# A change to a kernel

A Trainium2 kernel in raw Bass. Each change is traced through the code before it is run; then its result is given, and at the end why.

## The inputs

From the reference program:

~~~python
D_MODEL = 1024
BATCH = 1
SEQ = 512
DEPTH = 2
HEAD_DIM = 64
D_MIX = D_MODEL
RWKV_HEADS = (3 * D_MIX) // (8 * HEAD_DIM)
D_RWKV = RWKV_HEADS * HEAD_DIM
ATTN_HEADS = (3 * D_MIX) // (8 * HEAD_DIM)
D_ATTN = ATTN_HEADS * HEAD_DIM
D_CONV = D_MIX - D_RWKV - D_ATTN
DECAY_LORA = 32
ICLR_LORA = 32
GATE_LORA = 64
CONV_WIDTH = 31
DILATED_PATTERNS = ((128, 1), (512, 4), (2048, 16))
ATTN_BLOCK = 128
D_FF = 2816
NORM_EPS = 1e-6
RWKV_GN_EPS = 64e-5
CONV_LN_EPS = 1e-5
D_SHIFT = 3 * D_RWKV + DECAY_LORA + ICLR_LORA + GATE_LORA
D_IN = D_SHIFT + 3 * D_ATTN + 2 * D_CONV
N_A = DEPTH // 2
N_B = DEPTH - N_A
MEM_LEN = 256
MEM_HEADS = 4
MEM_DH = D_MODEL // (2 * MEM_HEADS)
MEM_WIDTH = MEM_HEADS * MEM_DH
GLA_HEADS = 4
GLA_DV = D_MODEL // (2 * GLA_HEADS)
GLA_DK = GLA_DV // 2
GLA_QK = GLA_HEADS * GLA_DK
GLA_V = GLA_HEADS * GLA_DV
GLA_RANK = 16
GLA_TAU = 16.0
GLA_CHUNK = 64
NSA_HEADS = 8
NSA_GROUPS = 2
NSA_HPG = NSA_HEADS // NSA_GROUPS
CMP_BLOCK = 32
EPS = 1e-6
def setup_inputs(seed=0):
    out = dict(first_inputs(seed))
    for name, value in second_inputs(seed + 1).items():
        if name != "x":
            out[name + "_2"] = value
    return out
def setup_inputs(seed=0):
    import zlib
    import numpy as np
    out = dict(_drawn_inputs(seed))
    spreads = {}
    factors = {'rwkv_w2': 3.643,
     'rwkv_ln_b': 5.383,
     'attn_q_norm': 4.761,
     'attn_k_norm': 4.672,
     'conv_dw_b': 2.773,
     'conv_ln_b': 5.671,
     'g_mix_2': 4.487,
     'g_ffn_2': 3.788,
     'g_mem_2': 8.0,
     'conv_b_2': 8.0,
     'a_b_alpha_2': 8.0,
     'a_g_head_2': 8.0,
     'g_kv_2': 8.0,
     'pe_k_2': 8.0,
     'pe_v_2': 34.752,
     'g_final_2': 7.939}
    for name, (base, spread) in spreads.items():
        noise = np.random.default_rng([zlib.crc32(name.encode()), seed]).standard_normal(out[name].shape)
        drawn = base * np.exp(spread * noise) if base else spread * noise
        out[name] = __import__('jax').numpy.asarray(drawn.astype(out[name].dtype))
    for name, factor in factors.items():
        out[name] = (out[name] * factor).astype(out[name].dtype)
    return out
~~~

## The kernel

This version passes the check below. Parts that the changes do not touch are left out, as marked.

~~~python
import math
from contextlib import ExitStack, contextmanager
from dataclasses import dataclass
from typing import Any
import numpy as np
import concourse.bass as bass
from concourse import mybir
F32 = mybir.dt.float32
F32R = mybir.dt.float32r
ALU = mybir.AluOpType
ACT = mybir.ActivationFunctionType
AX = mybir.AxisListType
# ... lines 13 to 19 left out
HD = 64
# ... lines 21 to 23 left out
RW = 3
# ... lines 25 to 27 left out
CH = 64
NCH = T // CH
GC = 32
W_IN_ORDER = [9, 3, 0, 6, 4, 1, 7, 5, 2, 8, 21, 22, 13, 14, 15, 10, 11, 12, 19, 20, 16, 17, 18]
# ... lines 32 to 41 left out
    at, out = 0, {}
# ... lines 43 to 61 left out
    same = lambda n: (i[:, None] // n == i[None, :] // n).astype(np.float32)
# ... lines 63 to 69 left out
    row = lambda v: np.broadcast_to(np.asarray(v, np.float32)[None, :], (P, len(v)))
# ... lines 71 to 111 left out
def chunk(ap, i):
    if isinstance(i, int):
        return ap[:, i, :]
    return ap[:, bass.ds(i, 1), :].rearrange("p a t -> p (a t)")
# ... lines 116 to 145 left out
        first = 0 if self.next.source == "x" else 2
# ... lines 147 to 153 left out
class Core:
# ... lines 155 to 174 left out
        at = lambda name, shape, offset, dt=F32: nc.alloc_sbuf_tensor_at(name, shape, dt, offset=base + 4 * offset)
# ... lines 176 to 193 left out
        self.ring = at("ring", [P, 11 * T], self.AT_WORK + 42 * T)
# ... lines 195 to 199 left out
        self.banks = [ctx.enter_context(nc.psum_tensor(f"bank{i}", [P, T], F32)) for i in range(8)]
# ... lines 201 to 214 left out
        mem, first, n = where
# ... lines 216 to 249 left out
        at = j + first
        src = self.dram[name][at:at + 1, :, :] if isinstance(at, int) else self.dram[name][bass.ds(at, 1), :, :]
        return src.rearrange("a p c -> p (a c)")
    def chain(self, products, source, gain=None, at_start=(), prefetched=0):
        nc, banks, R = self.nc, self.banks, self.SLOTS
# ... lines 255 to 291 left out
        with self.phases.phase(*names) as (block, *sems):
# ... lines 293 to 338 left out
            def _(pe):
                for p in products:
                    hi, lo = self.sources(p.source)
                    ready = own["hid_ready"] if p.source == "hid" else src_ready
                    def tile(i, k, n, p=p, hi=hi, lo=lo, ready=ready):
# ... lines 344 to 348 left out
                        for s, (J, t, _) in enumerate(parts_of(p, i, k)):
                            pe.wait_ge(tile_split, J + 1)
                            bank = p.banks_of(banks, k)[s if p.kind == "gated" else 0]
                            for c in range(p.weights[2]):
# ... lines 353 to 356 left out
                                last = c == p.weights[2] - 1
# ... lines 358 to 424 left out
            def _(dve):
# ... lines 426 to 447 left out
                for p in products:
                    def body(i, k, n, p=p):
# ... lines 450 to 463 left out
                        made = p.makes_beside(i)
# ... lines 465 to 532 left out
        one = lambda mem, i: self.units(mem, i, 1)[:, 0, :]
# ... lines 534 to 536 left out
        nc, banks, x9 = self.nc, self.banks, self.pj(9)
        for cc, first in enumerate(PREPARED_AT):
# ... lines 539 to 564 left out
        nc, banks, x9, kappa = self.nc, self.banks, self.pj(9), math.exp(-0.5)
# ... lines 566 to 569 left out
        for cc, first in enumerate(PREPARED_AT):
# ... lines 571 to 595 left out
    def prepare_vectors(self, dve, own, p, i):
        v, prepared = self.nc.vector, own["prepared"]
        ends = self.small[:, 0:RW * NCH].rearrange("p (c n) -> p c n", c=RW)
        for cc, first in enumerate(PREPARED_AT):
# ... lines 600 to 605 left out
            if i == first + 2:
# ... lines 607 to 609 left out
                v.tensor_scalar(bonus, a, -1.0, self.p1("k_a", cc), ALU.add, ALU.mult).then_inc(prepared, 1)
                dve.wait_ge(prepared, base + 2)
                v.tensor_tensor(before, cum, sigw, ALU.subtract).then_inc(prepared, 1)
            if i == first + 3:
# ... lines 614 to 617 left out
                v.scalar_tensor_tensor(k, bonus, 1.0, k, ALU.add, ALU.mult).then_inc(prepared, 1)
# ... lines 619 to 621 left out
            if i == first + 4:
# ... lines 623 to 628 left out
                v.tensor_copy(ends[:, cc, :], sigw[:, CH - 1:T:CH]).then_inc(prepared, 1)
            if i == first + 5:
# ... lines 631 to 635 left out
                v.scalar_tensor_tensor(val, sums[1][:, :], -1.0 / HD, val, ALU.mult, ALU.add).then_inc(prepared, 1)
        if i == p.order.index(20) + 1:
            for c in range(CV):
                dve.wait_ge(own["conv_opened"], c + 1)
                dve.wait_ge(own["bank_free"], p.tiles + p.order.index(19 + c) + 1)
# ... lines 641 to 655 left out
        one, fresh = self.make_source(p)
# ... lines 657 to 661 left out
    def make_hi(self, act, own, p, c):
        one, fresh = self.make_source(p)
        hi, _ = self.sources(p.source)
        act.wait_ge(own["made_fresh"], p.made + c + 1)
# ... lines 666 to 670 left out
    def make_lo(self, dve, own, p, c):
        v = self.nc.vector
        one, fresh = self.make_source(p)
        hi, lo = self.sources(p.source)
        dve.wait_ge(own["made_hi"], p.made + c + 1)
        v.tensor_tensor(lo[:, c, :], fresh[:, c % 2, :], hi[:, c, :].bitcast(F32), ALU.subtract).then_inc(own["src_ready"], 1)
        if p.source == "mem":
# ... lines 678 to 681 left out
            else:
                dve.wait_ge(own["made_sum"], c)
                v.tensor_tensor(total, total, self.mem_temps[:, 2, :], ALU.add).then_inc(own["made_sum"], 1)
    def square_added(self, act, own, p, i, k):
        nc, at = self.nc, KD * p.adds
        if p.next_gain is not None:
            act.wait_ge(own["next_ready"], i + (at + 1))
            nc.scalar.activation(chunk(self.src_hi, i), self.temps[:, 4 + k % 2, :], ACT.Copy).then_inc(own["next_hi"], 1)
        act.wait_ge(own["bank_free"], i + (p.tiles + 1))
        nc.scalar.activation(self.temps[:, 3, :], chunk(self.x, i), ACT.Square).then_inc(own["x_squared"], 1)
    def add_residual(self, dve, own, p, i, k):
        v, at = self.nc.vector, KD * p.adds
        fresh, squared = self.temps[:, 4 + k % 2, :], self.temps[:, 3, :]
        dve.wait_ge(own["part_done"], i * p.h + (p.parts + p.h))
        v.scalar_tensor_tensor(chunk(self.x, i), p.banks_of(self.banks, k)[0], float(p.factor), chunk(self.x, i),
                               ALU.mult, ALU.add).then_inc(own["bank_free"], 1)
        if p.next_gain is not None:
            dve.wait_ge(own["bank_free"], i + (p.tiles + 1))
            v.tensor_scalar(fresh, chunk(self.x, i), column(p.next_gain, i), None, ALU.mult).then_inc(own["next_ready"], 1)
            dve.wait_ge(own["next_hi"], i + (at + 1))
            v.tensor_tensor(chunk(self.src_lo, i), fresh, chunk(self.src_hi, i).bitcast(F32), ALU.subtract).then_inc(own["src_ready"], 1)
# ... lines 703 to 705 left out
        else:
            dve.wait_ge(own["sum_done"], i + at)
            v.tensor_tensor(self.squares, self.squares, squared, ALU.add).then_inc(own["sum_done"], 1)
    def open_gate(self, act, own, p, i, k):
        nc, at = self.nc, KF * p.gates
        one, prod = self.temps[:, k % 2, :], self.temps[:, 4 + k % 2, :]
# ... lines 712 to 717 left out
        nc.scalar.activation(chunk(self.hid_hi, i), prod, ACT.Copy).then_inc(own["hid_hi_ready"], 1)
    def multiply_gate(self, dve, own, p, i, k):
        v, at, rstd = self.nc.vector, KF * p.gates, self.rstd_of(p)
        gate, prod, raw = self.temps[:, k % 2, :], self.temps[:, 4 + k % 2, :], self.gate_room[:, k % 2, :]
        bank, taps_done = p.banks_of(self.banks, k), own["taps_done"]
# ... lines 723 to 725 left out
        if p.taps is None:
            v.tensor_tensor(gate, bank[0], rstd, ALU.mult).then_inc(own["gate_ready"], 1)
            v.tensor_tensor(prod, bank[1], rstd, ALU.mult).then_inc(own["bank_free"], 1)
        else:
            v.tensor_tensor(raw[:, 2:T + 2], bank[0], rstd, ALU.mult).then_inc(taps_done, 1)
            v.tensor_tensor(prod, bank[1], rstd, ALU.mult).then_inc(own["bank_free"], 1)
# ... lines 732 to 734 left out
            v.scalar_tensor_tensor(gate, raw[:, 1:T + 1], column(p.taps[1], i), gate, ALU.mult, ALU.add).then_inc(taps_done, 1)
            dve.wait_ge(taps_done, 3 * i + 4)
            v.scalar_tensor_tensor(gate, raw[:, 2:T + 2], column(p.taps[2], i), gate, ALU.mult, ALU.add).then_inc(own["gate_ready"], 1)
# ... lines 738 to 741 left out
        v.tensor_tensor(chunk(self.hid_lo, i), prod, chunk(self.hid_hi, i).bitcast(F32), ALU.subtract).then_inc(own["hid_ready"], 1)
    def mixed_source(self):
        return self.hid_hi[:, 0:KD, :], self.hid_lo[:, 0:KD, :]
    def attention_pairs(self, pairs, scale, values=(), finish=False, ahead=None):
        nc, banks = self.nc, self.banks
# ... lines 747 to 752 left out
        rows = [slice(0, HD), slice(HD, P)]
# ... lines 754 to 761 left out
        with self.phases.phase(*names) as (block, *sems):
            own = dict(zip(names, sems))
# ... lines 764 to 772 left out
            def _(pe):
                for g, (src, _) in enumerate(values):
                    for j in range(NT):
                        mm = nc.tensor.transpose(banks[4 + g][:, j * P:(j + 1) * P], src[:, j * P:(j + 1) * P], self.c("ident", P))
                    mm.then_inc(value_turned, 1)
                for s in range(n + 3):
# ... lines 779 to 794 left out
                    if s >= 3:
# ... lines 796 to 808 left out
                        for j in range(i + 1):
                            for e in range(2):
                                mm = nc.tensor.matmul(out[rows[e], i * P:(i + 1) * P], pairs[c]["sets"][b]["v"](j, e), ET[:, u % 2, e, j * P:(j + 1) * P],
                                                      start=(before is None and u == first_of[c] and j == 0),
                                                      stop=(u == last_of[c] and j == i), skip_group_check=True)
                        mm.then_inc(weighed, 1)
                    if 2 <= s <= n + 1:
# ... lines 816 to 818 left out
                        for e in range(2):
# ... lines 820 to 822 left out
                            for a in range(0, keys[u], P):
                                mm = nc.tensor.transpose(banks[4 + e][:, a:a + P], SE[:, u % 4, e, a:a + P], self.c("ident", P))
                            mm.then_inc(turned, 1)
            @block.scalar
            def _(act):
                if finish:
# ... lines 829 to 832 left out
                for s in range(n + 2):
# ... lines 834 to 849 left out
                    if finish:
                        self.finish_activations(act, own, s, n)
            @block.gpsimd
            def _(pool):
                for u in range(n):
                    c, i, b = units[u]
                    pool.wait_ge(inverted, (2 if pairs[c].get("gates") is not None else 1) * (u + 1))
# ... lines 857 to 859 left out
            def _(dve):
                v = nc.vector
                made_bias = 0
                def make_bias(c):
                    nonlocal made_bias
                    for to, dist, slope, rest in pairs[c]["make_bias"]:
                        v.scalar_tensor_tensor(to, dist, slope, rest, ALU.mult, ALU.add).then_inc(bias_ready, 1)
                        made_bias += 1
                def invert(u):
# ... lines 869 to 871 left out
                    gates = pairs[c].get("gates")
                    v.reciprocal(r, den[:, 2 * u:2 * u + 2]).then_inc(inverted, 1)
                    if gates is not None:
                        dve.wait_ge(inverted, 2 * u + 1)
                        v.tensor_tensor(r, r, gates(i, b), ALU.mult).then_inc(inverted, 1)
                    dve.wait_ge(inverted, (1 if gates is None else 2) * (u + 1))
# ... lines 878 to 883 left out
                for s in range(n + 3):
                    if s < n:
# ... lines 886 to 888 left out
                        for e in range(2):
# ... lines 890 to 893 left out
                            v.tensor_tensor_reduce(
                                out=SE[:, s % 4, e, 0:keys[s]], in0=score_bank(s, e)[:, 0:keys[s]],
                                in1=pairs[c]["bias"][e][:, T - keys[s]:T],
                                scale=-scale, scalar=-NEG_ROW, op0=ALU.add, op1=ALU.min,
# ... lines 898 to 904 left out
                        if u % 2:
                            dve.wait_ge(turned, 2 * u + 2)
                            if u >= 2:
                                dve.wait_ge(weighed, u - 1)
                            v.tensor_copy(ET[:, u % 2, 1, 0:keys[u]], banks[5][:, 0:keys[u]]).then_inc(copied_v, 1)
                    if s >= 3 and s - 3 == last_of[units[s - 3][0]]:
                        c = units[s - 3][0]
                        dve.wait_ge(weighed, s - 2)
                        v.tensor_copy(pairs[c]["out"], banks[6 + c % 2][:, :]).then_inc(out_done, 1)
                    if finish:
                        self.finish_vectors(dve, own, s)
    def p1(self, name, at=0, n=1):
        a = PC1[name] + at
# ... lines 918 to 927 stand in the diff
        three = lambda mem, i: [unit(mem, i + cc) for cc in range(RW)]
        Fr, Fk, Fv = ([self.pj(at + cc) for cc in range(RW)] for at in (0, 3, 6))
        Fa, Fb = ([self.prepared_memory(cc)[which] for cc in range(RW)] for which in (0, 1))
        V, A, B, K = (three("arena", at) for at in (0, 3, 9, 12))
        L, LT, L2, KA = (three("arena", at) for at in (18, 21, 24, 30))
        L2T, IT = three("h", 0), [unit("h", 3), unit("h", 4), self.pj(22)]
        O32, O64, G = three("ring", 0), [unit("ring", 3), unit("ring", 4), self.pj(9)], three("arena", 6)
        RK, MT = three("arena", 27), [self.mix[:, 3, :], self.mix[:, 4, :], unit("arena", 33)]
        N = self.units("arena", 15, 3)
        states_behind = lambda cc: self.arena[:, (15 + cc) * T - CH:(16 + cc) * T - CH]
        y, sq, _ = self.output_memory()
        ends = self.small[:, 0:RW * NCH].rearrange("p (c n) -> p c n", c=RW)
        rows = [slice(0, HD), slice(HD, P)]
        chunk = lambda u, c: u[:, c * CH:(c + 1) * CH]
# ... lines 942 to 956 stand in the diff
        with self.phases.phase(*names) as (block, multiplied, kept_v, kept_a, stepped_0, stepped_1, added_0, added_1, ends_scaled, term_ready, added,
                                           y_ready, squared, var_sum):
            stepped, added_to = (stepped_0, stepped_1), (added_0, added_1)
            @block.gpsimd
            def _(pool):
# ... lines 962 to 996 stand in the diff
                    for cc in range(RW):
                        mm = nc.tensor.matmul(scan_banks[e][rows[e], cc * CH:(cc + 1) * CH], chunk(MT[cc], c)[rows[e], :],
                                              N[rows[e], cc, (c - 1) * CH:c * CH], start=(cc == 0), stop=(cc == RW - 1), skip_group_check=True)
# ... lines 1000 to 1099 stand in the diff
                        pe.wait_ge(y_ready, RW)
                    nc.tensor.matmul(self.output_banks()[cc][:, :], self.c("head", P), sq[:, cc, :], start=True, stop=True).then_inc(var_sum, 1)
            @block.scalar
            def _(act):
                term = 0
                def keep(name, to):
                    nonlocal term
# ... lines 1107 to 1126 stand in the diff
                keep("w", L2T)
                keep("n2", [N[:, cc, :] for cc in range(RW)])
                assert term >= len(taps)
                for cc in range(RW):
                    act.wait_ge(y_ready, cc + 1)
                    nc.scalar.activation(sq[:, cc, :], y[:, cc, :], ACT.Square).then_inc(squared, 1)
            @block.vector
            def _(dve):
                v = nc.vector
                def masked(name, to, which):
                    for cc in range(RW):
                        dve.wait_ge(multiplied, made(name, cc))
                        v.tensor_tensor(chunks(to[cc]), chunks(bank_of[name, cc][:, :]), mask(which), ALU.mult).then_inc(kept_v, 1)
                def increased(name, to, old, ready):
                    for cc in range(RW):
                        dve.wait_ge(multiplied, made(name, cc))
                        if ready is not None:
                            dve.wait_ge(kept_v, in_v(ready, cc))
# ... lines 1145 to 1174 stand in the diff
                        dve.wait_ge(stepped[e], c)
                        if c == 1:
                            dve.wait_ge(kept_a, in_a("n2", RW - 1))
                        to = N[rows[e], :, c * CH:(c + 1) * CH]
                        v.tensor_tensor(to, to, scan_banks[e][rows[e], 0:RW * CH].rearrange("p (c f) -> p c f", c=RW), ALU.add).then_inc(added_to[e], 1)
                for cc in range(RW):
                    dve.wait_ge(multiplied, made("y3", cc))
                    v.tensor_copy(y[:, cc, :], bank_of["y3", cc][:, :]).then_inc(y_ready, 1)
    def dilated_attention(self, ahead):
        vt = self.units("arena", 15, 3).rearrange("p u t -> p (u t)").rearrange("p (n f) -> p n f", f=AT * P)
        bias = self.units("arena", 6, 6)
        pairs = []
        for c in range(AT):
            values = lambda j, e, c=c: vt[:, j, c * P + e * HD:c * P + (e + 1) * HD]
            heads = [2 * c, 2 * c + 1]
            pairs.append(dict(q=self.pj(10 + c), sets=[dict(k=self.pj(13 + c), v=values)], bias=[bias[:, h, :] for h in heads],
                              make_bias=[(bias[:, h, :], self.c("dist", T), -8.0 * dilated_slopes()[h], self.c("log_count", T)) for h in heads],
                              out=self.mix[:, RW + c, :]))
        self.attention_pairs(pairs, HD ** -0.5, values=[(self.pj(16 + c), vt[:, :, c * P:(c + 1) * P]) for c in range(AT)], finish=True, ahead=ahead)
# ... lines 1194 to 1198 left out
    def output_banks(self):
        return self.banks[2], self.banks[3], self.banks[7]
# ... lines 1201 to 1204 left out
    def finish_sums(self, pe, own, s):
        nc, bank = self.nc, self.banks[7]
        _, acc, _ = self.conv_memory()
        if s == 1:
            pe.wait_ge(own["y_logged"], 3)
            for c in range(CV):
                mm = nc.tensor.matmul(bank[:, :], self.c("ones", P), acc[:, c, :], start=(c == 0), stop=(c == CV - 1))
            mm.then_inc(own["conv_mean"], 1)
        if s == 3:
            for c in range(CV):
                pe.wait_ge(own["conv_squared"], c + 1)
                mm = nc.tensor.matmul(bank[:, :], self.c("ones", P), self.units("h", c, 1)[:, 0, :], start=(c == 0), stop=(c == CV - 1))
            mm.then_inc(own["conv_var"], 1)
    def finish_logs(self, act, own):
        _, _, rs = self.output_memory()
        for cc in range(RW):
            self.nc.scalar.activation(rs[:, cc, :], self.output_banks()[cc][:, :], ACT.Ln, bias=self.c("eps_gn"), scale=1.0 / HD).then_inc(own["y_logged"], 1)
    def finish_activations(self, act, own, s, n):
        nc = self.nc
        _, acc, _ = self.conv_memory()
        _, _, rs = self.output_memory()
# ... lines 1226 to 1243 left out
    def finish_vectors(self, dve, own, s):
        v, y_scaled = self.nc.vector, own["y_scaled"]
        _, acc, _ = self.conv_memory()
        y, _, rs = self.output_memory()
        conv_rs = self.units("h", 3, 1)[:, 0, :]
        if s == 1:
            dve.wait_ge(own["conv_mean"], 1)
            for c in range(CV):
                v.scalar_tensor_tensor(acc[:, c, :], self.banks[7][:, :], -1.0 / (CV * P), acc[:, c, :], ALU.mult, ALU.add).then_inc(own["conv_centred"], 1)
        if s in (5, 6, 7):
# ... lines 1254 to 1258 left out
            v.scalar_tensor_tensor(y[:, cc, :], y[:, cc, :], self.p1("ln_b", cc), bonus, ALU.add, ALU.add).then_inc(y_scaled, 1)
# ... lines 1260 to 1278 left out
    def conv_sums(self, pool, taps, term_ready, added):
        _, acc, slots = self.conv_memory()
        for k, (j, c) in enumerate(taps):
# ... lines 1282 to 1285 left out
            else:
                if k >= CV:
                    pool.wait_ge(added, k - CV + 1)
                self.nc.gpsimd.tensor_tensor(acc[:, c, late:], acc[:, c, late:], slots[k % 4][:, 0:T - late], ALU.add).then_inc(added, 1)
# ... lines 1290 to 1292 left out
    def layer_products(self, layer):
# ... lines 1294 to 1296 left out
        w_in = projected(("w_in", layer * M_IN, KD), M_IN, "x", self.proj[:, :, 1:T + 1], beside=[self.masks_load()],
                         order=W_IN_ORDER, heads=True)
# ... lines 1299 to 1304 left out
    def p2(self, name, at=0, n=1):
# ... lines 1306 to 1308 left out
        at = 19 * (T + 1)
        kv = self.big[:, at:at + 8 * MEM_T].rearrange("p (n t) -> p n t", t=MEM_T)
        self.mk, self.memory_values = kv[:, 0:4, :], kv[:, 4:8, :]
        self.mv = self.units("ring", 9, 2)
        return projected(("w_mem", layer * KD, KD), KD, "mem", kv, n=MEM_T, gain=self.p2("g_mem", layer * KD, KD))
    def memory_attention(self, first, done, gla=False, nsa=False, ahead=None):
        nc, banks, scale = self.nc, self.banks, P ** -0.5
# ... lines 1316 to 1322 left out
        with self.phases.phase(*names) as (block, *sems):
            own = dict(zip(names, sems))
# ... lines 1325 to 1351 left out
                                    mm = nc.tensor.transpose(banks[6 + g][:, at:at + P], self.memory_values[:, c, j * P:(j + 1) * P], self.c("ident", P))
# ... lines 1353 to 1377 left out
                            mm = nc.tensor.transpose(banks[2][:, j * P:(j + 1) * P], SE[:, u % 4, j * P:(j + 1) * P], self.c("ident", P))
# ... lines 1379 to 1445 left out
    def decay_activations(self, act, own, p, i):
        nc = self.nc
        z, low, mag, cum, ein, eout, _ = self.decay_memory(0)
        for cc, first in enumerate(DECAYED_AT):
# ... lines 1450 to 1458 left out
        if i == DECAYED_AT[1] + 2:
            for h in range(4):
                act.wait_ge(own["bank_free"], p.tiles + p.order.index(8 + h) + 1)
                nc.scalar.activation(self.pj(8 + h), self.pj(8 + h), ACT.Silu)
    def decay_vectors(self, dve, own, p, i):
        v = self.nc.vector
        ends = self.small[:, 0:2 * NGC].rearrange("p (c n) -> p c n", c=2)
        chunks = lambda u: u.rearrange("p (c t) -> p c t", t=GC)
        for cc, first in enumerate(DECAYED_AT):
            z, low, mag, cum, ein, eout, kt = self.decay_memory(cc)
            q, k = self.pj(cc), self.pj(2 + cc)
            if i == first:
# ... lines 1471 to 1473 left out
                v.tensor_scalar(z, self.banks[2 + cc][:, :], self.p2("b_alpha", cc), None, ALU.add).then_inc(own["z_ready"], 1)
# ... lines 1475 to 1491 left out
    def gla_units(self):
        flat = lambda w, f: self.units(*w).rearrange("p u t -> p (u t)").rearrange("p (n f) -> p n f", f=f)
        S = self.units("arena", 20, 8).rearrange("p u t -> p (u t)").rearrange("p (c n f) -> p c n f", c=2, f=P)
# ... lines 1495 to 1498 left out
        at = (2 * (c // 4 % 2) + cc) * P
        return self.banks[4 + c % 4][:, at:at + P]
    def gla_products(self, pe, own, s):
        nc, banks = self.nc, self.banks
        Kh, Vt, S, A = self.gla_units()
        _, sq, _ = self.gla_room()
        rows = [slice(0, HD), slice(HD, P)]
# ... lines 1506 to 1509 left out
                    mm = nc.tensor.transpose(tile(banks[4 + cc], i), tile(self.decay_memory(cc)[6], i), self.c("ident", P))
# ... lines 1511 to 1517 left out
                    mm = nc.tensor.transpose(tile(banks[4 + h], i), tile(self.pj(4 + h), i), self.c("ident", P))
# ... lines 1519 to 1559 left out
        nc, banks = self.nc, self.banks
        Kh, Vt, _, _ = self.gla_units()
# ... lines 1562 to 1581 left out
    def gla_vectors(self, dve, own, s):
        v, banks = self.nc.vector, self.banks
        Kh, Vt, S, A = self.gla_units()
        o, _, _ = self.gla_room()
# ... lines 1586 to 1616 left out
        o, _, rs = self.gla_room()
# ... lines 1618 to 1630 left out
        at = 10 * (T + 1)
# ... lines 1632 to 1657 left out
        both = [self.units("arena", at, 2).rearrange("p u t -> p (u t)").rearrange("p (c i e w) -> p c i e w", c=4, i=NT, e=2) for at in (28, 30)]
# ... lines 1659 to 1663 left out
    def nsa_sums(self, pe, own, s):
        nc, banks, GB, W = self.nc, self.banks, 2 * NCMP, GC
# ... lines 1666 to 1668 left out
                mm = nc.tensor.transpose(banks[4][:, i * 24:(i + 1) * 24], self.pj(8)[0:24, i * P:(i + 1) * P], self.c("ident", 24, 24))
# ... lines 1670 to 1685 left out
                mm = nc.tensor.transpose(banks[6 + n][:, m * GB:(m + 1) * GB], ge[:, m * P:(m + 1) * P], self.c("ident", GB, GB))
# ... lines 1687 to 1707 left out
        if s in (16, 17):
            S = self.weights_memory()[1]
# ... lines 1710 to 1712 left out
                    mm = nc.tensor.transpose(banks[4 + c][0:2 * W, i * P:(i + 1) * P], S[:, c, i].rearrange("p e w -> p (e w)"), self.c("ident", P))
                mm.then_inc(own["weights_turned"], 1)
    def nsa_activations(self, act, own, s):
        nc, banks = self.nc, self.banks
# ... lines 1717 to 1724 left out
        if s in (13, 14):
            S = self.weights_memory()[1]
            half = S[:, 2 * (s - 13):2 * (s - 12)].rearrange("p c i e w -> p (c i e) w")
# ... lines 1728 to 1734 left out
        v, banks, chain, cmp_chain, W = self.nc.vector, self.banks, own["chain"], own["cmp_chain"], GC
        kv = self.nsa_places()[0]
        bias, S, top, den, rec = self.weights_memory()
# ... lines 1738 to 1855 left out
        core = Core(nc, ctx, dram)
# ... lines 1857 to 1859 left out
        core.chain([gate, down, w_in], source="x", gain=p2("norm_ffn1", 0))
# ... lines 1861 to 1882 left out
    two = lambda v: np.concatenate([v, v]).reshape(P, 1)
# ... lines 1884 to 1890 left out
        par1.append(np.concatenate(cols, axis=1))
# ... lines 1892 to 1940 left out
~~~

## The check

Each version is built for the chip and then run in the instruction-level simulator with its race detector on. The run must end, and the outputs must be finite and agree with the reference within bounds. A version can fail by a data race, a semaphore race, a deadlock, NaN or inf, wrong values, a read of memory that it has not written, or a refusal by the build. The simulator fills memory that was never written with NaN and refuses most reads of bytes that still belong to an earlier tile. The race detector takes semaphore waits and drains, with what follows from them, as order. Queue order serves between TensorE's matmuls and transposes, except in the row-tile case below; on another engine it does not order a compute instruction's write after an earlier compute instruction's read, whatever the distance. It also counts as data races, when nothing orders them, two engines on one PSUM bank and 32-partition quadrant, reads included; two matmuls from different row tiles of one tiling mode into one bank and quadrant; and two Pool instructions in which different Q7 cores both read or both write the same 16 partitions, the cores being counted from each operand's start partition. A wait on an engine's compute instruction covers its earlier compute instructions. Most reads of SBUF or PSUM bytes last written under another tensor's name are refused, padding included.

## Change 1, to the kernel above

~~~diff
--- before.py
+++ after.py
@@ -918,10 +918,11 @@
         return self.par1[:, a:a + n]
     def pj(self, c):
         return self.proj[:, c, 1:T + 1]
-    RWKV_PRODUCTS = ("lt", "l", "v", "a", "sq2", "sq2t", "ka", "up1", "sq4", "sq4t", "mv", "up2", "sq8", "g", "up3", "rk", "turn", "c1",
-                     "b", "up4", "up4t", "k", "c2", "up5", "n1", "u", "w", "q", "mt", "n2", "y1", "y2", "y3")
-    RWKV_VECTOR = ("lt", "l", "started", "o32", "o64", "ka", "up1", "up2", "g", "up3", "rk", "up4", "up4t", "up5", "q", "mt")
-    RWKV_SCALAR = ("v", "a", "sq2", "sq2t", "sq4", "sq4t", "mv", "sq8", "turn", "c1", "b", "k", "c2", "u", "w", "n2")
+    RWKV_STAGES = (("lt", "v"), ("l", "ka"), ("a", "rk"), ("g", "sq2"), (None, "sq2t"), ("mv", "sq4"), (None, "up1"), ("b", "sq4t"), (None, "up2"),
+                   (None, "sq8"), (None, "up3"), ("c1", None), ("turn", "k"), ("up4t", "up4"), ("c2", None), ("up5", None), (None, "u"), ("q", "w"),
+                   ("mt", "n1"), ("n2", "y1"), ("y2", None), (None, "y3"))
+    RWKV_VECTOR = ("lt", "l", "o32", "o64", "started", "ka", "rk", "g", "up1", "up2", "up3", "up4", "up4t", "up5", "q", "mt")
+    RWKV_SCALAR = ("v", "a", "sq2", "sq2t", "mv", "sq4", "b", "sq4t", "sq8", "c1", "turn", "k", "c2", "u", "w", "n2")
     def rwkv_chunks(self):
         nc, banks = self.nc, self.banks
         unit = lambda mem, i: self.units(mem, i, 1)[:, 0, :]
@@ -942,15 +943,26 @@
         chunks = lambda u: u.rearrange("p (c t) -> p c t", t=CH)
         mask = lambda name: self.c(name, CH).unsqueeze(1).to_broadcast([P, NCH, CH])
         end = lambda cc: ends[:, cc, :].unsqueeze(2).to_broadcast([P, NCH, CH])
-        made = lambda name, cc: RW * self.RWKV_PRODUCTS.index(name) + cc + 1
-        in_v = lambda name, cc: RW * self.RWKV_VECTOR.index(name) + cc + 1
+        made_at, order = {}, []
+        for cross, straight in self.RWKV_STAGES:
+            for cc in range(RW):
+                for name in (cross, straight):
+                    if name is not None:
+                        made_at[name, cc] = len(made_at) + 1
+                        if name not in ("n2", "y2", "y3"):
+                            order.append((name, cc))
+        made = lambda name, cc: made_at[name, cc]
+        kept_first = self.RWKV_VECTOR.index("up4")
+        in_v = lambda name, cc: (RW * kept_first + 2 * cc + 1 + (name == "up4t") if name in ("up4", "up4t")
+                                 else RW * self.RWKV_VECTOR.index(name) + cc + 1)
         in_a = lambda name, cc: RW * self.RWKV_SCALAR.index(name) + cc + 1
-        ring = [(name, cc) for name in self.RWKV_PRODUCTS if name not in ("l", "n1", "n2", "y1", "y2", "y3") for cc in range(RW)]
-        bank_of = {at: banks[i % 5] for i, at in enumerate(ring)}
+        ring = [banks[i] for i in (5, 4, 2, 3, 7, 0, 1, 6)]
+        bank_of = {at: ring[i % 8] for i, at in enumerate(order)}
         for cc in range(RW):
-            for name in ("l", "n1", "n2", "y1", "y2", "y3"):
-                bank_of[name, cc] = banks[5 + cc]
-        scan_banks = [banks[(len(ring) + e) % 5] for e in range(2)]
+            bank_of["n2", cc] = bank_of["n1", cc]
+            bank_of["y2", cc] = bank_of["y3", cc] = bank_of["y1", cc]
+        scan_banks = [bank_of["mt", 1], bank_of["mt", 2]]
+        assert not any(bank_of["y1", cc] is bank for cc in range(RW) for bank in self.output_banks())
         taps = [(j, c) for j in reversed(range(TAPS)) for c in range(CV)]
         names = ("multiplied", "kept_v", "kept_a", "stepped_0", "stepped_1", "added_0", "added_1", "ends_scaled", "term_ready", "added",
                  "y_ready", "squared", "var_sum")
@@ -962,35 +974,31 @@
                 self.conv_sums(pool, taps, term_ready, added)
             @block.tensor
             def _(pe):
-                behind = None
-                def half(at, lhs, rhs, e, c):
-                    first = at[0] not in ("n2", "y2", "y3")
-                    r = rhs[rows[e], :] if rhs.shape[1] == CH else chunk(rhs, c)[rows[e], :]
-                    return nc.tensor.matmul(chunk(bank_of[at], c)[rows[e], :], chunk(lhs, c)[rows[e], :], r,
-                                            start=first and c == 0, stop=(c == NCH - 1), skip_group_check=True)
-                def product(name, cc, lhs, rhs, skip=0):
+                behind = ()
+                def rows_of(work, r, c):
+                    (name, cc), lhs, rhs, cross, skip = work
+                    to = rhs[rows[r], :] if rhs.shape[1] == CH else chunk(rhs, c)[rows[r], :]
+                    return nc.tensor.matmul(chunk(bank_of[name, cc], c)[rows[r ^ cross], :], chunk(lhs, c)[rows[r], :], to,
+                                            start=c == 0 and name not in ("n2", "y2", "y3"), stop=(c == NCH - 1), skip_group_check=True)
+                def stage(cc, cross=None, straight=None, skip=0):
                     nonlocal behind
-                    at = (name, cc)
-                    if at in ring and ring.index(at) >= 5:
-                        last = ring[ring.index(at) - 5]
-                        if last[0] in self.RWKV_SCALAR:
-                            pe.wait_ge(kept_a, in_a(*last))
-                        else:
-                            pe.wait_ge(kept_v, in_v(*last))
+                    works = [((w[0], cc), w[1], w[2], crossed, skip) for w, crossed in ((cross, 1), (straight, 0)) if w is not None]
+                    for at, _, _, _, _ in works:
+                        if at in order and order.index(at) >= 8:
+                            name, n = order[order.index(at) - 8]
+                            if name in self.RWKV_SCALAR:
+                                pe.wait_ge(kept_a, in_a(name, n))
+                            else:
+                                pe.wait_ge(kept_v, in_v("o64" if name == "l" else name, n))
+                    last = {}
                     for c in range(NCH):
-                        if c >= skip:
-                            half(at, lhs, rhs, 0, c)
-                        if behind is not None and c >= behind[3]:
-                            mm = half(*behind[0:3], 1, c)
-                    if behind is not None:
-                        mm.then_inc(multiplied, 1)
-                    behind = (at, lhs, rhs, skip)
-                def finish():
-                    nonlocal behind
-                    for c in range(behind[3], NCH):
-                        mm = half(*behind[0:3], 1, c)
-                    mm.then_inc(multiplied, 1)
-                    behind = None
+                        for r, some in ((0, works), (1, behind)):
+                            for work in some:
+                                if c >= work[4]:
+                                    last[work[0]] = rows_of(work, r, c)
+                    for work in behind:
+                        last[work[0]].then_inc(multiplied, 1)
+                    behind = works
                 def step(e, c):
                     if c > 1:
                         pe.wait_ge(added_to[e], c - 1)
@@ -1000,100 +1008,76 @@
                     mm.then_inc(stepped[e], 1)
                 ident = self.c("ident2", CH)
                 for cc in range(RW):
-                    product("lt", cc, Fb[cc], Fa[cc])
-                for cc in range(RW):
-                    product("l", cc, Fa[cc], Fb[cc])
-                for cc in range(RW):
-                    product("v", cc, Fv[cc], ident)
-                for cc in range(RW):
-                    product("a", cc, Fa[cc], ident)
+                    stage(cc, cross=("lt", Fb[cc], Fa[cc]), straight=("v", Fv[cc], ident))
+                for cc in range(RW):
+                    stage(cc, cross=("l", Fa[cc], Fb[cc]), straight=("ka", Fk[cc], Fa[cc]))
+                for cc in range(RW):
+                    stage(cc, cross=("a", Fa[cc], ident), straight=("rk", Fk[cc], Fr[cc]))
                 for cc in range(RW):
                     pe.wait_ge(kept_v, in_v("l", cc))
-                    product("sq2", cc, LT[cc], L[cc])
-                for cc in range(RW):
-                    product("sq2t", cc, L[cc], LT[cc])
-                for cc in range(RW):
-                    product("ka", cc, Fk[cc], Fa[cc])
-                for cc in range(RW):
-                    pe.wait_ge(kept_a, in_a("sq2", cc))
+                    stage(cc, cross=("g", Fb[cc], Fr[cc]), straight=("sq2", LT[cc], L[cc]))
+                for cc in range(RW):
+                    stage(cc, straight=("sq2t", L[cc], LT[cc]))
+                for cc in range(RW):
+                    pe.wait_ge(kept_a, in_a("sq2t", cc))
+                    pe.wait_ge(kept_v, in_v("ka", cc))
+                    stage(cc, cross=("mv", KA[cc], V[cc]), straight=("sq4", L2T[cc], L2[cc]))
+                for cc in range(RW):
                     pe.wait_ge(kept_v, in_v("started", cc))
-                    product("up1", cc, L2[cc], IT[cc])
-                for cc in range(RW):
-                    pe.wait_ge(kept_a, in_a("sq2t", cc))
-                    product("sq4", cc, L2T[cc], L2[cc])
-                for cc in range(RW):
-                    product("sq4t", cc, L2[cc], L2T[cc])
-                for cc in range(RW):
-                    pe.wait_ge(kept_v, in_v("ka", cc))
-                    product("mv", cc, KA[cc], V[cc])
+                    stage(cc, straight=("up1", L2[cc], IT[cc]))
+                for cc in range(RW):
+                    pe.wait_ge(ends_scaled, cc + 1)
+                    stage(cc, cross=("b", Fb[cc], ident), straight=("sq4t", L2[cc], L2T[cc]))
                 for cc in range(RW):
                     pe.wait_ge(kept_a, in_a("sq4", cc))
                     pe.wait_ge(kept_v, in_v("up1", cc))
-                    product("up2", cc, L[cc], IT[cc])
+                    stage(cc, straight=("up2", L[cc], IT[cc]))
                 for cc in range(RW):
                     pe.wait_ge(kept_a, in_a("sq4t", cc))
-                    product("sq8", cc, LT[cc], L[cc])
-                for cc in range(RW):
-                    product("g", cc, Fb[cc], Fr[cc])
+                    stage(cc, straight=("sq8", LT[cc], L[cc]))
                 for cc in range(RW):
                     pe.wait_ge(kept_a, in_a("sq8", cc))
                     pe.wait_ge(kept_v, in_v("up2", cc))
-                    product("up3", cc, L2[cc], IT[cc])
-                for cc in range(RW):
-                    product("rk", cc, Fk[cc], Fr[cc])
+                    stage(cc, straight=("up3", L2[cc], IT[cc]))
                 for cc in range(RW):
                     pe.wait_ge(kept_v, in_v("up3", cc))
-                    product("turn", cc, IT[cc], ident)
-                for cc in range(RW):
-                    product("c1", cc, O32[cc], IT[cc])
-                for cc in range(RW):
-                    pe.wait_ge(ends_scaled, RW + 2 * cc + 1)
-                    product("b", cc, Fb[cc], ident)
-                for cc in range(RW):
-                    pe.wait_ge(kept_a, in_a("c1", cc))
-                    product("up4", cc, L[cc], L2T[cc])
-                for cc in range(RW):
-                    product("up4t", cc, L2T[cc], L[cc])
-                for cc in range(RW):
-                    pe.wait_ge(ends_scaled, RW + 2 * cc + 2)
-                    product("k", cc, Fk[cc], ident)
+                    stage(cc, cross=("c1", O32[cc], IT[cc]))
+                for cc in range(RW):
+                    pe.wait_ge(ends_scaled, 2 * RW + cc + 1)
+                    stage(cc, cross=("turn", IT[cc], ident), straight=("k", Fk[cc], ident))
+                for cc in range(RW):
+                    pe.wait_ge(kept_a, in_a("turn", cc))
+                    stage(cc, cross=("up4t", L2T[cc], L[cc]), straight=("up4", L[cc], L2T[cc]))
                 for cc in range(RW):
                     pe.wait_ge(kept_v, in_v("up4t", cc))
-                    product("c2", cc, O64[cc], IT[cc])
+                    stage(cc, cross=("c2", O64[cc], IT[cc]))
                 for cc in range(RW):
                     pe.wait_ge(kept_a, in_a("c2", cc))
-                    product("up5", cc, LT[cc], L2[cc])
-                for cc in range(RW):
-                    product("n1", cc, K[cc], V[cc])
+                    stage(cc, cross=("up5", LT[cc], L2[cc]))
                 for cc in range(RW):
                     pe.wait_ge(kept_v, in_v("up5", cc))
-                    product("u", cc, IT[cc], A[cc])
-                for cc in range(RW):
-                    product("w", cc, IT[cc], KA[cc])
+                    stage(cc, straight=("u", IT[cc], A[cc]))
                 for cc in range(RW):
                     pe.wait_ge(kept_a, in_a("u", cc))
-                    product("q", cc, L[cc], G[cc])
-                for cc in range(RW):
-                    product("mt", cc, L[cc], B[cc])
+                    stage(cc, cross=("q", L[cc], G[cc]), straight=("w", IT[cc], KA[cc]))
+                for cc in range(RW):
+                    stage(cc, cross=("mt", L[cc], B[cc]), straight=("n1", K[cc], V[cc]))
                 for cc in range(RW):
                     pe.wait_ge(kept_a, in_a("w", cc))
-                    product("n2", cc, B[cc], L2T[cc])
-                pe.wait_ge(kept_a, in_a("n2", 0))
-                product("y1", 0, V[0], RK[0])
+                    stage(cc, cross=("n2", B[cc], L2T[cc]), straight=("y1", V[cc], RK[cc]))
+                stage(0, cross=("y2", L2T[0], G[0]))
                 pe.wait_ge(kept_v, in_v("mt", RW - 1))
                 pe.wait_ge(kept_a, in_a("n2", RW - 1))
                 for c in range(1, NCH - 1):
                     for e in range(2):
                         step(e, c)
-                    if c <= 2:
-                        product("y1", c, V[c], RK[c])
-                    elif c <= 5:
-                        product("y2", c - 3, L2T[c - 3], G[c - 3])
+                    if c < RW:
+                        stage(c, cross=("y2", L2T[c], G[c]))
                 for e in range(2):
                     pe.wait_ge(added_to[e], NCH - 2)
                 for cc in range(RW):
-                    product("y3", cc, states_behind(cc), Fr[cc], skip=1)
-                finish()
+                    stage(cc, straight=("y3", states_behind(cc), Fr[cc]), skip=1)
+                stage(RW)
                 for cc in range(RW):
                     pe.wait_ge(squared, cc + 1)
                     if cc == RW - 1:
@@ -1107,20 +1091,20 @@
                     for cc in range(RW):
                         act.wait_ge(multiplied, made(name, cc))
                         nc.scalar.activation(to[cc], bank_of[name, cc][:, :], ACT.Copy).then_inc(kept_a, 1)
-                    more = dict(sq2t=6, mv=4, sq8=8, b=6, c2=6, w=6, n2=8).get(name, 2)
+                    more = dict(sq2=2, sq4=2, b=6, sq8=6, c1=2, u=2, n2=8).get(name, 4)
                     self.conv_terms(act, taps, term, more, term_ready, added)
                     term += more
                 keep("v", V)
                 keep("a", A)
                 keep("sq2", L2)
                 keep("sq2t", L2T)
+                keep("mv", KA)
                 keep("sq4", L)
+                keep("b", B)
                 keep("sq4t", LT)
-                keep("mv", KA)
                 keep("sq8", L2)
+                keep("c1", L)
                 keep("turn", L2T)
-                keep("c1", L)
-                keep("b", B)
                 keep("k", K)
                 keep("c2", L2)
                 keep("u", L)
@@ -1145,30 +1129,32 @@
                         v.tensor_tensor(to[cc], old[cc], bank_of[name, cc][:, :], ALU.add).then_inc(kept_v, 1)
                 masked("lt", LT, "m16T")
                 masked("l", L, "m16")
+                masked("l", O32, "m32")
+                masked("l", O64, "m64")
                 for cc in range(RW):
                     dve.wait_ge(kept_v, in_v("lt", cc))
                     v.tensor_tensor(chunks(IT[cc]), chunks(LT[cc]), mask("ident2"), ALU.add).then_inc(kept_v, 1)
-                masked("l", O32, "m32")
-                masked("l", O64, "m64")
                 masked("ka", KA, "strictT")
+                masked("rk", RK, "inclT")
+                masked("g", G, "inclT")
+                for cc in range(RW):
+                    v.tensor_tensor(chunks(Fb[cc]), chunks(Fb[cc]), end(cc), ALU.mult).then_inc(ends_scaled, 1)
                 increased("up1", IT, IT, "started")
                 for cc in range(RW):
                     v.tensor_tensor(chunks(MT[cc]), mask("ident2"), end(cc), ALU.mult).then_inc(ends_scaled, 1)
+                for cc in range(RW):
+                    v.tensor_tensor(chunks(Fk[cc]), chunks(Fk[cc]), end(cc), ALU.mult).then_inc(ends_scaled, 1)
                 increased("up2", IT, IT, "up1")
-                masked("g", G, "inclT")
                 increased("up3", IT, IT, "up2")
-                masked("rk", RK, "inclT")
-                for cc in range(RW):
-                    v.tensor_tensor(chunks(Fb[cc]), chunks(Fb[cc]), end(cc), ALU.mult).then_inc(ends_scaled, 1)
-                    v.tensor_tensor(chunks(Fk[cc]), chunks(Fk[cc]), end(cc), ALU.mult).then_inc(ends_scaled, 1)
                 for cc in range(RW):
                     dve.wait_ge(kept_a, in_a("turn", cc))
                     dve.wait_ge(multiplied, made("up4", cc))
                     v.tensor_tensor(LT[cc], L2T[cc], bank_of["up4", cc][:, :], ALU.add).then_inc(kept_v, 1)
-                increased("up4t", IT, IT, "up3")
+                    dve.wait_ge(kept_v, in_v("up3", cc))
+                    v.tensor_tensor(IT[cc], IT[cc], bank_of["up4t", cc][:, :], ALU.add).then_inc(kept_v, 1)
                 increased("up5", IT, IT, "up4t")
                 increased("q", Fr, Fr, None)
-                dve.wait_ge(ends_scaled, RW)
+                dve.wait_ge(ends_scaled, 2 * RW)
                 increased("mt", MT, MT, None)
                 for c in range(1, NCH - 1):
                     for e in range(2):
~~~

### Trace

1. Hunks in order.
- Name tuples: `RWKV_STAGES` pairs a cross and a straight product; the DVE and ACT orders change.
- Numbering: `made`, `in_v`, an eight-bank ring (5,4,2,3,7,0,1,6), and shared banks for n1/n2 and y1/y2/y3.
- PE: `rows_of` sends rows[r] to rows[r ^ cross]. `stage` runs r=0 of new works and r=1 of `behind`.
- PE calls are regrouped, with new `ends_scaled` thresholds.
- ACT: keep order and conv term counts change.
- DVE: masks, end scalings and the up4/up4t interleave move.

2. DVE counts. Code order is lt, l, o32, o64, started, ka, rk, g, up1, up2, up3, then per cc up4 and up4t, then up5, q, mt. This matches the tuple. `in_v("up4t",cc)` = 3·11+2cc+2 = 35, 37, 39, and up5 starts at 3·13+1 = 40. `made("up4",cc)` exceeds `made("up4t",cc)`, so waiting for up4 also covers the up4t bank that DVE reads next. The counts agree.

3. `ends_scaled`: Fb gives 1..3, MT 4..6, Fk 7..9. b waits cc+1, k waits 6+cc+1, mt on DVE waits 6. Fb is scaled after `masked("g")` has waited for every g, its last unscaled reader; Fk is scaled after rk. These orders hold.

4. Do head halves match? Parity 0 means unswapped. LT, L, O32, O64, A and G become 1; V, KA, RK, K stay 0. mv crosses (0 to 1); L2, L2T, IT are 1; b gives B=1. c1 and turn cross 1 to 0, up4 straight stays 0 (LT=0), and up4t crosses 0 to 1, matching IT. c2 crosses to 0, up5 crosses back to 1. u gives L=1, w gives 1, q and mt cross to 0 where Fr and MT are. n1 (0), n2 (1 crossed to 0), y1 (0), y2 (crossed to 0) and y3 (0) agree. Values are consistent.

5. Banks. Order indices: lt/v 0-5, l/ka 6-11, a/rk 12-17, g/sq2 18-23, sq2t 24-26, mv/sq4 27-32, up1 33-35, b/sq4t 36-41, up2 42-44, sq8 45-47, up3 48-50, c1 51-53, turn/k 54-59, up4t/up4 60-65, c2 66-68, up5 69-71, u 72-74, q/w 75-80, mt/n1 81-86, y1 87-89. mt: banks 4, 3, 0. n1: banks 2, 7, 1. y1: banks 6, 5, 4. Output banks 2, 3, 7 avoid 6, 5, 4, so the assert passes. Scan banks are 3 and 0, opened after `in_v("mt", RW - 1)`.

6. Can a ring wait block forever? First trip needing it: ka,1 (9) waits v,0 and the first reuse, g-like cases such as a,1 (14), wait for "o64" of l,0. l,2 finishes in stage (a,0), before that. Middle: sq2t,2 (26) waits g,0 (18), already finished. Last: y1,2 (89) waits mt,0 (81), finished in stage (mt,1). Each required increment is issued at least one stage earlier. `multiplied` goes up on each behind work's last r=1 matmul, cross first, as `made_at` counts. No cycle appears.

7. Buffer reuse. `keep("sq4t", LT)` overwrites LT that DVE read in "started"; the up1 stages wait for `in_v("started", cc)` before sq4t. `keep("sq8", L2)` follows the multiplied count of sq8, after up1, sq4 and sq4t. `keep("w", L2T)` follows up5, whose count is behind the DVE read of L2T in up4. ACT terms: 4+4+2+4+4+2+6+4+6+2+4+4+4+2+4+8 = 64, and taps are 31·2 = 62, so the assert holds. The placement of `prepared_memory` is left out.

8. Within one product, does one bank and quadrant see both row tiles? A cross product sends r=0 to partitions 64-127 and r=1 to 0-63; a straight one does the reverse. Each half bank has a single row tile. Ring reuse between products goes through the consumer's `kept_a` or `kept_v`, which covers both halves. This closes for ring products.

9. The accumulating pairs bypass the ring: `bank_of["n2", cc] = bank_of["n1", cc]`. For cc=0, bank 2: n1 is straight, so its r=1 half (row tile 64-127) writes partitions 64-127 during stage (mt,1). n2 is cross, so its r=0 half (row tile 0-63) writes partitions 64-127 of bank 2 in stage (n2,0). Both use 64-row operands, the same tiling mode, and they name the same columns.

10. Is there a wait between them? Stage (mt,2) waits for q,1 and w,1 (indices 77 and 78). Before stage (n2,0) the line is `pe.wait_ge(kept_a, in_a("w", cc))`, met by w,0. The ring wait is for y1,0: index 79, which is q,2, finished in stage (mt,0). Every one of these products finished before n1,0's r=1 matmuls were issued, in stage (mt,1). ACT's copy of w waits only for `made("w", ...)`, below `made("n1",0)`. No path through a semaphore covers n1,0's second half.

11. Does queue order serve? The Trainium skill's PSUM page says different row tiles cannot access one bank at the same time and that software must synchronise them; two such TensorE writes of one tiling mode into one bank and quadrant raise the collision or give silently wrong sums. Its TensorE page describes in-order completion of matmuls, but the check excludes queue order across row tiles. The removed version sent e to rows[e] always, so n1 and n2 shared one row tile per quadrant; that protection is gone.

12. The same occurs further on. y1,0 r=1 writes bank 6 partitions 64-127 in stage (n2,1); `stage(0, cross=("y2", L2T[0], G[0]))` writes them from row tile 0, with waits only for w,1, w,2 and mt,0 between (mt,0 finished in stage (mt,1)). At the end, y2,2's r=1 half writes bank 4 partitions 0-63 in stage (y3,0), and y3,2's r=0 half writes them in stage (y3,2) with no wait.

13. Weighing: parity, counts, ring release and operand placement (partition 64 in, partition 0 out is a row and column tile pair) hold. The missing order between n1,0 and n2,0 is met first and depends on no timing for a detector that builds order from semaphores. The forecast is a data race in PSUM bank 2, quadrants 2 and 3, between matmuls of different row tiles.

Verdict before the run: it fails with a data race (chance of passing: 17 in 100).

### Result

The version failed with a data race.

~~~text
PsumBankConflict: PSUM bank conflict (core 0): PE WRITE(bank2) and the earlier PE WRITE(bank2) both use PSUM bank 2, partitions 64-95, and nothing orders them: the earlier instruction is PE instruction #3506 and engine PE is only synchronized with PE instructions through #3473. PSUM collision: two Tensor Engine matmuls from different row tiles (stationary operands at SBUF partitions 64 and 0, tiling mode 64x64) write the same PSUM bank quadrant (partitions 64-127 and 64-127) without ordering. The PE array runs different row tiles of one tiling mode concurrently; on trn2 this is NRT error 1004 (PSUM_COLLISION) at 4 or more fp32 columns per matmul and silently wrong sums at 1-2 columns.
Prior Instruction I-4402 :  PE Matmult out=[dt.float32@bank2_set+33216:[[512, 64], [1, 64]]] in=[dt.float32@arena_63_set+1114560:[[17408, 64], [1, 64]], dt.float32@arena_63_set+1120704:[[17408, 64], [1, 64]]] start_tensor_calc=False stop_tensor_calc=True tile_size=(64, 64) tile_position=(64, 64)  update:S[multiplied_4]++1
Current Instruction I-4439 :  PE Matmult wait:S[kept_v_4]>=45 out=[dt.float32@bank2_set+32768:[[512, 64], [1, 64]]] in=[dt.float32@hspace_64_set:[[4096, 64], [1, 64]], dt.float32@arena_63_set+4608:[[17408, 64], [1, 64]]] start_tensor_calc=False stop_tensor_calc=False tile_size=(64, 64) tile_position=(0, 64) 
~~~

## Trying a fix

Steps 9 and 10 found it: bank2's prior write at tile_position (64, 64) is `n1`,0's last matmul, and the current one at (0, 64) opens `n2`,0. Its `kept_v` wait of 45 covers only `q`,2. Step 12's `y1`/`y2`/`y3` pairs need the same completion waits.

~~~diff
--- before.py
+++ after.py
@@ -1065,5 +1065,7 @@
                 for cc in range(RW):
                     pe.wait_ge(kept_a, in_a("w", cc))
+                    pe.wait_ge(multiplied, made("n1", cc))
                     stage(cc, cross=("n2", B[cc], L2T[cc]), straight=("y1", V[cc], RK[cc]))
+                pe.wait_ge(multiplied, made("y1", 0))
                 stage(0, cross=("y2", L2T[0], G[0]))
                 pe.wait_ge(kept_v, in_v("mt", RW - 1))
@@ -1073,8 +1075,10 @@
                         step(e, c)
                     if c < RW:
+                        pe.wait_ge(multiplied, made("y1", c))
                         stage(c, cross=("y2", L2T[c], G[c]))
                 for e in range(2):
                     pe.wait_ge(added_to[e], NCH - 2)
                 for cc in range(RW):
+                    pe.wait_ge(multiplied, made("y2", cc))
                     stage(cc, straight=("y3", states_behind(cc), Fr[cc]), skip=1)
                 stage(RW)
~~~

Each wait covers both halves of the product already in the bank. The counts are 83, 85, 87 for `n1`, 89, 91, 93 for `y1` and 94, 95, 96 for `y2`. Each is reached by matmuls issued in an earlier stage, the closest being `n1`,2 in stage (`n2`,0), so PE cannot block itself. The remaining risk is a second fault hidden behind the first, in left-out memory placements or in the regrouped products. A pass is likelier. Chance of passing: 84 in 100.

The patched version passed the check.

The run confirms that the waits close every conflict the check sees; no chip ran the patched version. It cures the fault. "covers only `q`,2" is false: 45 covers everything on DVE through it. "the closest being `n1`,2" is false: all nine have one stage between. Four, `y1`,1, `y1`,2, `y2`,0 and `y2`,1, add no order: the `n2` and `added_to` waits imply it.

## Why change 1 failed

The deciding rule is on the PSUM page of the Trainium skill: software must order different row tiles of one tiling mode on one bank and quadrant. In the previous kernel `half` kept `rows[e]` on both sides, which protected these lines.

Chip harm is unclear, not run. The rule names a real collision, but it needs overlap in time; stage (mt,2), 32 matmuls, lies between, and the TensorE page has matmuls completing in order.

The trace in hindsight. The forecast was right. Steps 9 and 10 decided it. Step 6 is false in "First trip needing it: ka,1 (9)": the first is l,1 at index 8, waiting for lt,0. Step 12 is false in "waits only for w,1, w,2 and mt,0 between": w,1's wait comes before y1,0's second half, so only those for w,2 and mt,0 lie between. Its conclusion stands; the patched version orders both y pairs named there. The pass also settles in the simulator the doubts on parity, counts and deadlock in steps 2 to 7. Step 7 left `prepared_memory` open on left-out lines.

